# A change to a kernel

A Trainium2 kernel in Tile. Each change is traced through the code before it is run; then its result is given, and at the end why.

## The inputs

From the reference program:

~~~python
D_MODEL = 1024
BATCH = 1
SEQ = 1024
DEPTH = 2
GRID_W = 64
CTX_LEN = 256
N_EVEN = (DEPTH + 1) // 2
N_ODD = DEPTH // 2
N_MOD = 6
EPS = 1e-6
ROPE_THETA = 10000.0
BLOCK = 128
NEG_INF = -1e30
CONV_A_DIM = D_MODEL // 2
CONV_A_WIDTH = 31
WIN_HEADS = 8
WIN_KV_HEADS = 2
WIN_HEAD_DIM = 64
WINDOW = 128
LRU_DIM = D_MODEL // 2
LRU_BLOCKS = 8
LRU_BLOCK_DIM = LRU_DIM // LRU_BLOCKS
LRU_CONV_WIDTH = 4
LRU_C = 8.0
MLA_HEADS = 8
MLA_Q_RANK = 384
MLA_KV_RANK = 256
MLA_NOPE = 64
MLA_ROPE = 32
MLA_V = 64
FFN_DIM = 2816
FFN_CONV_WIDTH = 3
AB_IN = 2 * CONV_A_DIM + (WIN_HEADS + 2 * WIN_KV_HEADS) * WIN_HEAD_DIM
AB_OUT = CONV_A_DIM + WIN_HEADS * WIN_HEAD_DIM
CD_IN = 2 * LRU_DIM + MLA_Q_RANK + MLA_KV_RANK + MLA_ROPE
CD_OUT = LRU_DIM + MLA_HEADS * MLA_V
kernel_name = "hybrid_prefix_dit_block"
~~~

The reference program's inputs, by name, type and shape:

~~~text
x: float32 [1, 1024, 1024]
c: float32 [1, 1024]
ctx: float32 [1, 256, 1024]
c_ctx: float32 [1024]
w_mod: float32 [2, 1024, 6144]
b_mod: float32 [2, 6144]
norm_g: float32 [2, 4, 1024]
ffn_w_up: float32 [2, 1024, 5632]
ffn_conv_w: float32 [2, 3, 2816]
ffn_conv_b: float32 [2, 2816]
ffn_w_down: float32 [2, 2816, 1024]
ab_w_in: float32 [1, 1024, 1792]
a_conv_w: float32 [1, 31, 512]
a_conv_b: float32 [1, 512]
a_ln_g: float32 [1, 512]
a_ln_b: float32 [1, 512]
b_sink: float32 [1, 8]
ab_w_out: float32 [1, 1024, 1024]
cd_w_in: float32 [1, 1024, 1696]
lru_conv_w: float32 [1, 2, 4, 512]
lru_conv_b: float32 [1, 2, 512]
lru_gate_w: float32 [1, 2, 2, 8, 64, 64]
lru_gate_b: float32 [1, 2, 2, 512]
lru_lambda: float32 [1, 2, 512]
mla_q_norm: float32 [1, 384]
mla_w_uq: float32 [1, 384, 768]
mla_kv_norm: float32 [1, 256]
mla_w_ukv: float32 [1, 256, 1024]
cd_w_out: float32 [1, 1024, 1024]
~~~

## The kernel

This version passes the check below. Parts that the changes do not touch are left out, as marked.

~~~python
from collections import deque
from contextlib import ExitStack, contextmanager
import numpy as np
import concourse.bass as bass
import concourse.tile as tile
from concourse import mybir
from concourse._compat import with_exitstack
from concourse.masks import make_identity
F32 = mybir.dt.float32
F32R = mybir.dt.float32r
AF = mybir.ActivationFunctionType
ALU = mybir.AluOpType
AX = mybir.AxisListType
PSUM = bass.MemoryType.PSUM
DRAM = bass.MemoryType.DRAM
D = 1024
SEQ = 1024
CTX = 256
FF = 2816
NF = FF // 128
EPS = 1e-6
TOK = (512, 512, 256)
OFF = (0, 512, 1024)
GRP = 3
W3 = 1
YV = 2.5
YC = 30.0
YP2 = 18.0
LAGC = 2
GRPS = 3, 3, 3, 3, 3, 3, 1, 3
SQB = 3
P0W = "V"
YR = 6.0
YP = 18.0
YL = 1.5, 1.0, 1.5
YM = 3.0
YM0 = 4.0
YF = 6.0
O0 = "G"
MS = ((0, 5), (1, 1), (1, 0), (1, 2), (1, 4), (1, 3), (1, 5)), ()
PTAPS = 8
WS = {"p0": P0W, "o0": O0, "f0": "GV", "c0": "GV", "p1": "GV", "m1": "G", "o1": "V", "f1": "G"}
PB0 = 4
LAG0 = 3
PT0 = 5
E0 = "VSV"
PROJ0 = "g0 g1 q0 g2 q1 g3 k q23".split()
CY = 7.0
VS = (2, 2, 2, 2, 3, 3, 3, 3, 1, 1)
# ... lines 50 to 55 stand in the diff
YU = 14.0
PACE = 2.3
N0 = "SG"
QE0 = "VGG"
LY = (2.0, 1.0, 1.0, 2.0, 1.0, 1.0)
GY = 30.0, 4.0
DH = "s"
DL = "s"
QE00 = "GVV"
KE = "VV"
LY0 = 10.0
PROJ1 = "cxkgr"
ORD0 = "BABABABABB"
PO1 = (), ("n+++++nn",)
PO0 = (), (), ()
PU0 = (), (), ()
LNT = "GVV"
LNS = (), ("n+++++++", "V"), ("n+++++++", "V")
TQ = ()
GL = ()
XTS = 1
YRL = 3.0
Y0L = 1.0
TE = "VGVGVGVV"
TC = 4
YB = {2: 0, 5: 1.5}
YBL = 1.0
YBP = {2: 0, 5: 2.0}
YXO = 2.0
TH = 1
OR0 = ()
GO0 = 0, 1, 2
YPO = 0, 1
U2 = 0, 1
PU1 = (), ("n+++++nn",)
@with_exitstack
def tile_backbone(ctx: ExitStack, tc: tile.TileContext, a: dict, out: bass.AP):
    nc = tc.nc
    V, S, G, T = nc.vector, nc.scalar, nc.gpsimd, nc.tensor
    DQ = {"s": nc.sync, "a": nc.scalar, "g": nc.gpsimd}
    cst = ctx.enter_context(tc.tile_pool(name="cst", bufs=1))
    pgp = ctx.enter_context(tc.tile_pool(name="pgp", bufs=24))
    wrp = ctx.enter_context(tc.tile_pool(name="wrp", bufs=2))
    wgp = ctx.enter_context(tc.tile_pool(name="wgp", bufs=2))
    wmp = [None]
    tp = ctx.enter_context(tc.tile_pool(name="tp", bufs=2))
# ... lines 102 to 110 left out
    def nm(s):
        uid[0] += 1
        return f"{s}{uid[0]}"
    psum_pools(mm=4)
# ... lines 115 to 126 left out
    ph = [None]
# ... lines 128 to 144 left out
    def spawn(gen, key="norm"):
        flows.setdefault(key, deque()).append([gen, 0.0])
# ... lines 147 to 162 left out
    def interleave(x, y, order):
        for o in order:
            next(x if o == "A" else y, None)
        for z in (x, y):
            for _ in z:
                pass
    def bank():
        return psum["mm"].tile([128, 512], F32, tag="mm", name=nm("mm"))
# ... lines 171 to 174 left out
    def ptmp(shape, dt, s, bufs):
        return ph[0].tile(shape, dt, tag=s, name=nm(s), bufs=bufs)
# ... lines 177 to 183 left out
    def gcopy(dst, src):
        G.tensor_scalar(dst, src, 1.0, 1.0, ALU.mult, ALU.mult)
    def norm1(e, dst, src, sc):
        if e == "S":
            S.mul(dst, src, sc)
        else:
            (G if e == "G" else V).tensor_scalar(dst, src, sc, 1.0, ALU.mult, ALU.mult)
    def f32(ap):
        return ap.bitcast(F32)
# ... lines 193 to 220 left out
    at = {}
# ... lines 222 to 226 left out
    def params(r, st):
        n = 0
        for key, ap in rows[r]:
            nc.scalar.dma_start(st[n:n + ap.shape[0]], ap)
            n += ap.shape[0]
        yield 6.0
        ps = bank()
        T.transpose(ps[:, 0:n], st[0:n], ident[0:n, 0:n])
# ... lines 235 to 242 left out
    def load_w(src, nk, m=128):
        raw = rawp[0].tile([128, 8, 128], F32, tag="wr", name=nm("wr"), **({} if rawp[0] is wrp else {"bufs": 3}))
        nc.sync.dma_start(raw[:, 0:nk, 0:m], src)
        return raw
    def split_w(raw, nk=8, m=128, pages=False, pool=None, **kw):
        hi, lo = (page([128, 8, 128], F32R, x) if pages else (pool or wgp).tile([128, 8, 128], F32R, tag=x, name=nm(x), **kw) for x in ("wh", "wl"))
        S.copy(hi[:, 0:nk, 0:m], raw[:, 0:nk, 0:m])
        e = WS[ws[0]]
        wn[0] += 1
        (G if e[wn[0] % len(e)] == "G" else V).tensor_sub(lo[:, 0:nk, 0:m], raw[:, 0:nk, 0:m], f32(hi[:, 0:nk, 0:m]))
        return hi, lo
    third = [0, 0]
    def wcol(w, c0, m=128, pool=None, **kw):
        third[1] += 1
        if third[0] and third[1] % 3 == 0:
            pool, kw = ph[0], {"bufs": third[0]}
        nk = w.shape[0] // 128
        return split_w(load_w(w[:, c0:c0 + m].rearrange("(k p) m -> p k m", p=128), nk, m), nk, m, pool=pool, **kw)
    def gemm(ps, w, xh, xl, order=None):
        n = len(xh)
        order = order or range(n)
        for i, k in enumerate(order):
            wh, wl = w[0][:, k], w[1][:, k]
            T.matmul(ps, wh, xh[k], start=i == 0, stop=False)
            T.matmul(ps, wh, xl[k], start=False, stop=False)
            T.matmul(ps, wl, xh[k], start=False, stop=i == n - 1)
        pump(n * max(256, ps.shape[1]) / 800.0)
    def split(src, hi, lo):
        r = S.copy(hi, src)
        V.tensor_sub(lo, src, f32(hi))
        return r
    sc = cst.tile([128, 8, 32], F32, name="sc")
    G.memset(sc, 0.0)
# ... lines 276 to 279 left out
    def mods(l, idx, pre=None, pool=None):
        w = 512 if pre else (256 if pool else 128)
        def load(n, q):
            raw = (pool or wmp[0]).tile([128, 4, w], F32, tag="wm", name=nm("wm"), bufs=2)
            c0 = idx * D + n * w
            nc.sync.dma_start(raw, a["w_mod"][l, q * 512:q * 512 + 512, c0:c0 + w].rearrange("(k p) m -> p k m", p=128))
            return raw
        def fin(ps, n):
            t = tmp(w)
            (S.copy if pool else V.tensor_copy)(t, ps)
            yield YF
            pr = bank()
# ... lines 292 to 295 left out
        if pre:
            pss = [bank(), bank()]
# ... lines 298 to 307 left out
        for n in range(nn):
            ps = bank()[:, 0:w]
# ... lines 310 to 316 left out
    def mods_v(l, idx):
        nv, w = (1 if l and idx > 1 else 2), 256
        raws = deque()
        def load(i):
            raw = wmp[0].tile([128, w], F32, tag="wm", name=nm("wm"), bufs=2)
            n, k = divmod(i, 8)
            nc.sync.dma_start(raw, a["w_mod"][l, k * 128:k * 128 + 128, idx * D + n * w:idx * D + n * w + w])
            raws.append(raw)
        load(0)
        for i in range(32):
# ... lines 327 to 329 left out
            raw, (n, k) = raws.popleft(), divmod(i, 8)
            if k == 0:
                acc = wmp[0].tile([128, nv, w], F32, tag="wa", name=nm("wa"), bufs=1)
            for v in range(nv):
                if k == 0:
                    V.tensor_scalar(acc[:, v], raw, sc[:, k, v:v + 1], None, ALU.mult)
                else:
                    V.scalar_tensor_tensor(acc[:, v], raw, sc[:, k, v:v + 1], acc[:, v], ALU.mult, ALU.add)
# ... lines 338 to 340 left out
            pr = bank()
# ... lines 342 to 353 left out
    def mod_pages(l, idx):
        res = []
        for k in range(8):
            res.append(page([128, 1024], F32, "wm"))
# ... lines 358 to 363 left out
    def rstd_y(acc, n, d):
        nt = n // 128
        pc = bank()
        for t in range(nt):
            for i, s in enumerate(acc):
                T.matmul(pc[:, t:t + 1], s[:, t * 128:t * 128 + 128], ones[:, 0:1], start=i == 0, stop=i == len(acc) - 1)
        st = tp.tile([128, 3, 4], F32, tag="rst", name=nm("rst"), bufs=3)
        v, y, q = (st[:, j, 0:nt] for j in range(3))
        V.tensor_scalar(v, pc[:, 0:nt], 1.0 / d, EPS, ALU.mult, ALU.add)
        V.tensor_scalar(y.bitcast(I32), v.bitcast(I32), -0.5, 1597463007.0, ALU.mult, ALU.add)
        for _ in range(3):
# ... lines 375 to 384 left out
    def rstd_b(dg, n):
        pb = bank()[:, 0:n]
        T.matmul(pb, ones, dg.rearrange("p t m -> p (t m)"), start=True, stop=True)
        return pb
    class Sq:
        def __init__(self, n, plan="n+++++++", eng="G"):
            self.n, self.acc, self.plan, self.eng, self.i = n, [], plan, V if eng == "V" else G, 0
        def add(self, src):
# ... lines 393 to 396 left out
            if new:
                self.acc.append(t)
            else:
                self.eng.tensor_add(self.acc[-1], t, self.acc[-1])
    def rstd(sq, d, res, yr=YR):
        dg = rstd_a(sq.acc, sq.n, d)
        yield yr
        res.append(rstd_b(dg, sq.n))
    def prenorm(l, g, xs, si, gi, hs, sq=None, dg=None, yb=0):
# ... lines 406 to 416 left out
        h = acts(g, 8, F32R, "hh"), acts(g, 8, F32R, "hl")
        for i in range(8):
# ... lines 419 to 424 left out
            else:
                S.activation(t, t, AF.Identity, bias=sh)
                S.copy(h[0][i], t)
                G.tensor_sub(h[1][i], t, f32(h[0][i]))
# ... lines 429 to 431 left out
    def postnorm(l, g, ys, sq, gi, xs, nx=None, yb=0):
# ... lines 433 to 435 left out
        for i in range(8):
            t = tmp(n)
            V.scalar_tensor_tensor(t, ys[i], mcol(l, gi, i, g), r[0], ALU.mult, ALU.mult)
            (G if yb and i in GL else V).tensor_add(xs[i], xs[i], t)
# ... lines 440 to 444 left out
    def update(l, g, ys, sq, gi, after=None, store=True, nxt=None, hs=None, plan=()):
# ... lines 446 to 462 left out
    def x_store(g, xs, after=None):
# ... lines 464 to 467 left out
    def x_new(g):
        w = 2 if g < 2 else 4
        xpages[g] = [page([128, w, TOK[g]], F32, "x") for _ in range(8 // w)]
        return [xpages[g][i // w][:, i % w] for i in range(8)]
    def x_load(g, after=None):
# ... lines 473 to 477 left out
    def x_raw(g):
# ... lines 479 to 481 left out
        for t in range(TOK[g] // 128):
            r = page([128, D], F32, "xr")
            nc.sync.dma_start(r, src[t0 + t * 128:t0 + t * 128 + 128])
            raws.append(r)
        return raws
    def x_in(g, raws):
        xs, sq = x_new(g), Sq(TOK[g])
        for i in range(8):
            ps = bank()
            for t, r in enumerate(raws):
                T.transpose(ps[:, t * 128:t * 128 + 128], r[:, i * 128:i * 128 + 128], ident)
            (S.copy if i % 2 else V.tensor_copy)(xs[i], ps[:, 0:TOK[g]])
# ... lines 494 to 502 left out
    def outproj(w, cat, g, make, plan=lambda g: (), order=None):
        n = TOK[g]
        ys, sq = make(g), Sq(n, *plan(g))
        for o in range(8):
            wt = wcol(w, o * 128)
            ps = bank()[:, 0:n]
            gemm(ps, wt, *cat[g], order)
            last = S.copy(ys[o], ps)
# ... lines 511 to 514 left out
    CW, UW = SEQ + 15 + CTX, SEQ + 15 + CTX + 30
    COFF = (0, 512, SEQ + 15)
    def mixer0(hs, nxt, xs0):
        w = a["ab_w_in"][0]
        pc = ph[0]
        rcos, rsin = pc.tile([128, 1024], F32, name="rcos", bufs=1), pc.tile([128, 1024], F32, name="rsin", bufs=1)
        protr = pc.tile([128, 3, 128], F32R, name="protr", bufs=1)
        with tc.tile_pool(name="m0a", bufs=1) as pa:
            prep = proj0(hs, w, pa, rcos, rsin, protr, xs0)
        psum_side("big", 2)
        cat = Lazy()
        with tc.tile_pool(name="m0b", bufs=1) as pb:
            attn0(pb, *prep, cat)
        ws[0] = "o0"
        with tc.tile_pool(name="m0o", bufs=8 * len(YPO)) as po:
            for i, g in enumerate(GO0):
                if i < 2:
                    spawn(cat.load(GO0[i + 1]), "cat")
                ys, sq, last = outproj(a["ab_w_out"][0], cat, g, (lambda g: [po.tile([128, 512], F32, tag="y", name=nm("y")) for _ in range(8)]) if g in YPO else (lambda g: acts(g, 8, F32, "y")), lambda g: PO0[g], range(7, -1, -1) if g in OR0 else None)
                drain("cat")
# ... lines 535 to 539 left out
    def proj0(hs, w, pa, rcos, rsin, protr, xs0):
        def conv(i, U):
# ... lines 542 to 544 left out
            S.activation(A, U[:, 15:15 + CW], AF.Identity, scale=wc(15), bias=cols("acb", i))
# ... lines 546 to 548 left out
            for c in range(nch):
                for k in pt[c::nch]:
                    P = pa.tile([128, CW], F32, tag="cp", name=nm("cp"), bufs=2)
                    G.tensor_scalar(P, U[:, k:k + CW], wc(k), 1.0, ALU.mult, ALU.mult)
                    if B is not None:
                        G.tensor_add(P, P, B)
                    B = P
# ... lines 556 to 562 left out
        st = pa.tile([128, CW], F32, tag="cp", name=nm("par"), bufs=2)
        for r in range(1, 5):
            spawn(params(r, st[:, r * 128 - 128:r * 128]), "par")
# ... lines 566 to 570 left out
        def glu(i):
            U = pa.tile([128, UW], F32, tag="u", name=nm("u"), bufs=2)
            for o in (0, SEQ + 15, UW - 15):
                G.memset(U[:, o:o + 15], 0.0)
            wt = wcol(w, 512 + i * 128)
            for g in range(3):
                ps = bank()[:, 0:TOK[g]]
# ... lines 578 to 582 left out
            for g in range(3):
                ps = bank()[:, 0:TOK[g]]
# ... lines 585 to 591 left out
        def kvproj():
# ... lines 593 to 595 left out
            wk, wv = wcol(w, 1536), wcol(w, 1664)
            for g in range(3):
                n = TOK[g]
                ps = bank()[:, 0:n]
                gemm(ps, wk, *hs[g])
                if g < 2:
                    kh, kl = tmp(dt=F32R), tmp(dt=F32R)
                    split(ps, kh, kl)
                else:
                    V.tensor_copy(KFC[:, 0], ps)
                p2 = bank()[:, 0:n]
                gemm(p2, wv, *hs[g])
                S.copy(VF[:, OFF[g]:OFF[g] + n] if g < 2 else KFC[:, 1], p2)
                if g < 2:
                    pp = bank()
# ... lines 611 to 616 left out
        def kstack(kv):
            for src, (h0, l0) in ((KF, KH[kv]), (KFC[:, 0], (KH[2][:, kv, 0], KH[2][:, kv, 1]))):
                p0 = 64 * kv
                src = src[p0:p0 + 64]
                for q0 in (p0, 64 - p0):
                    S.copy(h0[q0:q0 + 64], src)
                for q0 in (0, 64):
                    (V if KE[kv] == "V" else G).tensor_sub(l0[q0:q0 + 64], src, f32(h0[p0:p0 + 64]))
        def vstack(VP, VC):
            for g in range(3):
                nt = TOK[g] // 128
                vs = VF[:, OFF[g]:OFF[g] + 512] if g < 2 else KFC[:, 1]
                pt = bank()
                for t in range(nt):
                    T.transpose(pt[:, t * 128:t * 128 + 128], vs[:, t * 128:t * 128 + 128], ident)
                S.copy(VC if g == 2 else VP[:, g * 512:g * 512 + 512], pt[:, 0:TOK[g]])
        def qstack(i, res):
            QX = [V if e == "V" else G for e in (QE0 if i else QE00)]
            RAW = [(page([128, 1024], F32R, "sraw"), ptmp([128, 256], F32R, "srawc", 4)) for _ in range(2)]
            ROT = [page([128, 1024], F32R, "srot") for _ in range(2)]
            res[i] = RAW, ROT
            for g in range(3):
# ... lines 639 to 642 left out
                for j in range(2):
                    p0 = 64 * j
                    S.copy(dst[j][p0:p0 + 64], src[p0:p0 + 64])
                    QX[0].tensor_sub(dst[j][64 - p0:128 - p0], src[p0:p0 + 64], f32(dst[j][p0:p0 + 64]))
                yield 4.0
                if g < 2:
                    pp = bank()
# ... lines 650 to 656 left out
                    for j in range(2):
                        p0 = 64 * j
                        r = ROT[j][:, OFF[g]:OFF[g] + n]
                        S.copy(r[p0:p0 + 64], m1[p0:p0 + 64])
# ... lines 661 to 663 left out
        def stacks():
            KH.extend([page([128, 1024], F32R, "k") for _ in range(2)] for _ in range(2))
            KH.append(page([128, 2, 2, 256], F32R, "kc"))
            spawn(qstack(0, qs), "q")
            kstack(0)
        def qproj(*ii):
            wts = [wcol(w, 1024 + i * 128) for i in ii]
            for g in range(3):
                for i, wt in zip(ii, wts):
                    ps = bank()[:, 0:TOK[g]]
# ... lines 674 to 679 left out
        for k, step in enumerate(PROJ0):
            if 1 <= k <= 3:
                spawn(mods(0, 1 + k, None, pa), "bg")
            if step[0] == "g":
                glu(int(step[1]))
            elif step[0] == "q":
                qproj(*(int(q) for q in step[1:]))
# ... lines 687 to 692 left out
    def attn0(pc, KH, KC, vstack, kstack, qstack, qs, cat):
        msk = pc.tile([128, 1152], F32, name="msk")
        nc.scalar.dma_start(msk, a["win_mask"])
        sink = pc.tile([128, 8], F32, name="sink")
        nc.scalar.dma_start(sink, a["b_sink"].to_broadcast([128, 8]))
        nsink = pc.tile([128, 8], F32, name="nsink")
        V.tensor_scalar_mul(nsink, sink, -1.0)
        cath, catl = [[], [], []], [[], [], []]
        def load(g):
# ... lines 702 to 707 left out
            e = V if LNT[g] == "V" else G
# ... lines 709 to 712 left out
            pm = bank()[:, 0:n]
# ... lines 714 to 723 left out
            for i in range(4):
                S.activation(cs[i], cs[i], AF.Silu, scale=cols("alg", i), bias=cols("alb", i))
# ... lines 726 to 728 left out
            for i in range(4):
# ... lines 730 to 732 left out
                S.copy(h4[i], cs[i])
                G.tensor_sub(l4[i], cs[i], f32(h4[i]))
            cat[g] = h4 + cath[g], l4 + catl[g]
        cat.load = load
        def scores(i, b, RAW, ROT, res):
            kv = i // 2
            pair = pc.tile([128, 1282], F32, tag="p", name=nm("p"), bufs=PB0).rearrange("p (j n) -> p j n", j=2)
            mx = pc.tile([128, 2], F32, tag="mx", name=nm("mx"), bufs=4)
            nmx = pc.tile([128, 2], F32, tag="nmx", name=nm("nmx"), bufs=4)
            den = pc.tile([128, 2], F32, tag="den", name=nm("den"), bufs=4)
            ss = []
            for j in range(2):
# ... lines 745 to 759 left out
                if j == 0:
                    gcopy(pair[:, :, n], sink[:, 2 * i:2 * i + 2])
                    res += [[pair[:, j] for j in range(2)], kt]
                V.tensor_tensor_reduce(out=pair[:, j, 0:n], in0=s[:, 512 - nw:768], in1=mk, op0=ALU.add, op1=ALU.max, scale=1.0, scalar=-3.0e38, accum_out=mx[:, j:j + 1])
# ... lines 764 to 766 left out
            for j in range(2):
                S.activation(pair[:, j, 0:n + 1], pair[:, j, 0:n + 1], AF.Exp, bias=nmx[:, j:j + 1], accum_out=den[:, j:j + 1])
                yield
            V.reciprocal(den, den)
            for j in range(2):
                norm1(N0[j], pair[:, j, 0:n], pair[:, j, 0:n], den[:, j:j + 1])
        pos = {}
        def pv(i, b, ps, kt, ofs, g):
            v0 = 64 * (i // 2)
            if ofs == 0:
                pos[i, g] = bank()
            po = pos[i, g]
            prev = None
            def mms():
                ks, pts = prev
                for k, t in enumerate(ks):
                    src, o = (VP, t * 128 + v0) if t < 8 else (VC, t * 128 - 1024 + v0)
                    for j in range(2):
                        T.matmul(po[64 * j:64 * j + 64, ofs:ofs + 128], src[:, o:o + 64], pts[:, k * 256 + j * 128:k * 256 + j * 128 + 128], start=t == kt[0], stop=t == 9)
            for o in range(0, len(kt), 2):
                ks = kt[o:o + 2]
                pt = bank()
# ... lines 789 to 791 left out
                pts = pc.tile([128, 512], F32, tag="pt", name=nm("pt"), bufs=PT0)
                n = 256 * len(ks)
                {"S": S.copy, "V": V.tensor_copy, "G": gcopy}[E0[o // 2]](pts[:, 0:n], pt[:, 0:n])
# ... lines 795 to 800 left out
            if ofs + 128 == TOK[g]:
                split(po[:, 0:TOK[g]], cath[g][i], catl[g][i])
        VC = pc.tile([128, 256], F32, name="vc")
        VP = page([128, 1024], F32, "vp")
        vstack(VP, VC)
        pend = deque(iter(()) for _ in range(LAG0))
        for i in range(4):
# ... lines 808 to 814 left out
            for b in range(10):
# ... lines 816 to 820 left out
                if b == 1 and i == 3:
                    spawn(load(0), "cat")
                res = []
                interleave(scores(i, b, RAW, ROT, res), pend.popleft(), ORD0)
                pend.append(pv(i, b, res[0], res[1], (b % 4) * 128, g))
                pump(4.0)
            drain("q")
        for p in pend:
            for _ in p:
                pass
        drain("cat")
# ... lines 832 to 838 left out
    def rot_w(dst, src):
        d = dst.rearrange("p k (a b c) -> p k a b c", a=2, b=2)
        s = src.rearrange("p k (a b c) -> p k a b c", a=2, b=2)
        for k in range(dst.shape[1]):
            G.tensor_scalar(d[:, k, :, 0], s[:, k, :, 1], -1.0, 1.0, ALU.mult, ALU.mult)
            gcopy(d[:, k, :, 1], s[:, k, :, 0])
    def lru_setup(pc):
        GW = [page([128, 8, 128], F32, "gw") for _ in range(2)]
        for d in range(2):
            G.memset(GW[d], 0.0)
# ... lines 849 to 852 left out
        e, z, z2, p = (pc.tile([128, 8], F32, name=nm("sp"), tag=f"sp{q}", bufs=1) for q in range(4))
        S.activation(e, lam, AF.Abs)
        S.activation(e, e, AF.Exp, scale=-1.0)
# ... lines 856 to 866 left out
        sp = pc.tile([128, 2, 8], F32, name="sp8", bufs=1)
        V.tensor_scalar(sp[:, 0], p, 8.0, None, ALU.mult)
        V.tensor_scalar(sp[:, 1], p, -8.0, None, ALU.mult)
        tiny = pc.tile([128, 1], F32, name="tiny", bufs=1)
        V.memset(tiny, 1e-34)
        return GW, sp, tiny
    def lru(todo, x5, GW, sp, tiny, done):
# ... lines 874 to 876 left out
        def taps(i):
            XB = x5("xb", 1)
            for o in (0, 1027, 1286):
                G.memset(XB[:, o:o + 3], 0.0)
# ... lines 881 to 884 left out
            for d in range(2):
                x = x5("xc", 4)[:, 0:XW]
                XC.append(x)
# ... lines 888 to 896 left out
        for i in range(4):
# ... lines 898 to 902 left out
            R, I, TT = ([x5(n, 2)[:, 0:XW] for _ in range(2)] for n in ("r", "i", "tt"))
            for d in range(2):
# ... lines 905 to 907 left out
                for q, dst in ((0, R[d]), (1, I[d])):
                    for g in range(3):
                        ps = bank()[:, 0:TOK[g]]
                        T.matmul(ps, GW[d][:, q * 4 + i], seg(x, g), start=True, stop=True)
                        last = S.activation(seg(dst, g), ps, AF.Sigmoid, bias=cols("lgb", (d * 2 + q) * 4 + i))
                    yield LY[1]
                G.tensor_mul(I[d], I[d], x)
            for d in range(2):
                c0 = d * 4 + i
                last = gate(S.activation(TT[d], R[d], AF.Tanh, scale=sp[:, 0, c0:c0 + 1]), last)
            if i + 1 in todo:
                XN = yield from taps(i + 1)
            yield LY[2]
            for d in range(2):
                c0 = d * 4 + i
                gate(S.activation(R[d], R[d], AF.Exp, scale=sp[:, 1, c0:c0 + 1]), last)
            A2 = XC
            for d in range(2):
                last = S.activation(A2[d], R[d], AF.Square)
                V.scalar_tensor_tensor(TT[d], A2[d], 1.0, TT[d], ALU.add, ALU.mult)
            yield LY[3]
            for d in range(2):
                gate(S.activation(TT[d], TT[d], AF.Sqrt, bias=tiny), last)
            yield LY[4]
            for d in range(2):
                V.tensor_mul(TT[d], TT[d], I[d])
                st = (lambda t, p, q: t[:, p:q][:, ::-1]) if d else (lambda t, p, q: t[:, p:q])
                V.tensor_tensor_scan(st(A2[d], 1027, XW), st(R[d], 1027, XW), st(TT[d], 1027, XW), 0.0, ALU.mult, ALU.add)
                init = A2[d][:, 1027:1028] if d else A2[d][:, XW - 1:XW]
                V.tensor_tensor_scan(st(A2[d], 0, 1024), st(R[d], 0, 1024), st(TT[d], 0, 1024), init, ALU.mult, ALU.add)
                yield LY[5]
            G.tensor_add(A2[0][:, 0:1024], A2[0][:, 0:1024], A2[1][:, 0:1024])
            DQ[DH].dma_start(hsd[:, i], A2[0][:, 0:1024])
            done(i, "h")
    def mixer1(hs, nxt):
        pc = ph[0]
        w = a["cd_w_in"][0]
        tab = pc.tile([128, 1024], F32, name="tab", bufs=1)
        nc.scalar.dma_start(tab[64:96], a["rope2_s"][64:96])
        nc.scalar.dma_start(tab[96:128], a["rope2_c"][96:128])
        KR = pc.tile([128, 1280], F32, name="kr", bufs=1)
        G.memset(KR[64:128], 0.0)
        G.memset(KR[96:97, 0:SEQ], -1.0)
        wv = []
        psum_side("ca", 1)
        with tc.tile_pool(name="m1a", bufs=1) as pa:
            proj1(hs, w, pa, tab, KR, wv)
        with tc.tile_pool(name="m1b", bufs=1) as pb:
            cat = mla(pb, tab, KR, wv)
        ws[0] = "o1"
        with tc.tile_pool(name="m1o", bufs=8) as po:
            for g in range(2):
                if g < 1:
                    spawn(cat.load(1), "cat")
                ys, sq, last = outproj(a["cd_w_out"][0], cat, g, lambda g: acts(g, 8, F32, "y") if g else [po.tile([128, 512], F32, tag="y", name=nm("y")) for _ in range(8)], lambda g: PO1[g])
                drain("cat")
                spawn(update(1, g, ys, sq, 2, last, True, (1, 3, 4), nxt, PU1[g]))
            pumping[0] = True
            while (1, 0) not in posted:
                advance(flows["norm"])
            pumping[0] = False
    def proj1(hs, w, pa, tab, KR, wv):
        def x5(s, n):
            return pa.tile([128, 1289], F32, tag=s, name=nm(s), bufs=n)
        def normed(nt, gs, c0, dst, key, d):
            drain("nrm")
            sq = [Sq(TOK[g]) for g in gs]
            for i in range(nt):
                wt = wcol(w, c0 + i * 128)
                for g in gs:
                    n = TOK[g]
                    ps = bank()[:, 0:n]
                    gemm(ps, wt, *hs[g])
                    t = tmp(n)
                    V.tensor_copy(t, ps)
                    nc.sync.dma_start(dst[:, i, OFF[g]:OFF[g] + n], t)
                    sq[g].add(t)
            def fin():
                yield KY[0]
                for g in gs:
                    n = TOK[g]
                    r = []
                    yield from rstd(sq[g], d, r)
                    for i in range(nt):
                        t = tmp(n)
                        nc.sync.dma_start(t, dst[:, i, OFF[g]:OFF[g] + n])
                        V.scalar_tensor_tensor(t, t, cols(key, i), r[0], ALU.mult, ALU.mult)
                        nc.sync.dma_start(dst[:, i, OFF[g]:OFF[g] + n], t)
                    yield KY[1]
            spawn(fin(), "nrm")
        def gated(i, key):
            ready.setdefault(i, set()).add(key)
            if len(ready[i]) < 2:
# ... lines 1001 to 1015 left out
        def p_xb():
            for gs in ((0, 1), (2,)):
                for i in range(4):
                    wt = wcol(w, i * 128)
                    for g in gs:
                        n = TOK[g]
                        ps = bank()[:, 0:n]
# ... lines 1023 to 1027 left out
                        todo.add(i)
        def p_cq():
            normed(3, (0, 1), 1024, cqd, "qn", 384)
        def p_kv():
            normed(2, (0, 1, 2), 1408, kvd, "kvn", 256)
        def p_kr():
            wkr = load_w(w[:, 1664:1696].rearrange("(k p) m -> p k m", p=128), 8, 32)
            stg = wrp.tile([128, 8, 128], F32, tag="wr", name=nm("stg"))
            G.memset(stg[:, :, 0:64], 0.0)
            gcopy(stg[:, :, 96:128], wkr[:, :, 0:32])
            rot_w(stg[:, :, 64:96], wkr[:, :, 0:32])
            wt = split_w(stg)
            for g in range(3):
                n = TOK[g]
                ps = bank()[:, 0:n]
                gemm(ps, wt, *hs[g])
                sl = slice(OFF[g], OFF[g] + n)
                if g < 2:
                    t = tmp(n)
                    t2 = tmp(n)
                    V.tensor_mul(t[64:96], ps[64:96], tab[64:96, sl])
                    V.tensor_mul(t2[64:96], ps[96:128], tab[96:128, sl])
                    V.tensor_add(KR[64:96, sl], t[64:96], t2[64:96])
                else:
                    V.tensor_copy(KR[96:128, sl], ps[96:128])
        def p_gt():
            for i in range(4):
                if i == VW:
                    raw = wrp.tile([128, 8, 128], F32, tag="wr", name=nm("wr"))
                    src = a["mla_w_ukv"][0].rearrange("(k p) (h t m) -> t p k h m", p=128, t=2, m=64)
                    for k in range(2):
                        nc.sync.dma_start(raw[:, 4 * k:4 * k + 4].rearrange("p a (h m) -> p (a h) m", m=64), src[1, :, k])
                    wv.extend(split_w(raw, pages=True))
                wt = wcol(w, 512 + i * 128)
                for g in range(2):
                    ps = bank()
                    gemm(ps, wt, *hs[g])
                    t = tmp()
                    S.activation(t, ps, AF.Gelu_apprx_tanh)
                    DQ[DL].dma_start(cld[:, i, OFF[g]:OFF[g] + 512], t)
                gated(i, "g")
        for p in PROJ1:
            {"x": p_xb, "c": p_cq, "k": p_kv, "r": p_kr, "g": p_gt}[p]()
        drain("lru")
        drain("nrm")
    def mla(pc, tab, KR, wv):
        ws[0] = "m1"
        ckv = []
        for g in range(3):
            n = TOK[g]
            h, l = acts(g, 2, F32R, "kvh"), acts(g, 2, F32R, "kvl")
            for i in range(2):
                t = tmp(n)
                nc.sync.dma_start(t, kvd[:, i, OFF[g]:OFF[g] + n])
                last = split(t, h[i], l[i])
                if g == GK:
                    after = last
            ckv.append((h, l))
        NK = 3
        K = []
        for _ in range(NK):
            kh, kl, kc = page([128, 1024], F32R, "kh"), page([128, 1024], F32R, "kl"), pc.tile([128, 2, 256], F32R, tag="kc", name=nm("kc"), bufs=NK)
            if not K:
                split(KR[64:128, 0:SEQ], kh[64:128], kl[64:128])
                split(KR[64:128, SEQ:], kc[64:128, 0], kc[64:128, 1])
            else:
                for dst, src in zip((kh, kl, kc), K[0]):
                    gcopy(dst[64:128], f32(src[64:128]))
            K.append((kh, kl, kc))
        cq, cqp = [], [[page([128, 1024], F32R, nm_) for nm_ in ("cqh", "cql")] for _ in range(3)]
        for g in range(2):
            sl = slice(OFF[g], OFF[g] + 512)
            for i in range(3):
                t = tmp()
                nc.sync.dma_start(t, cqd[:, i, sl])
                split(t, cqp[i][0][:, sl], cqp[i][1][:, sl])
            cq.append(([c[0][:, sl] for c in cqp], [c[1][:, sl] for c in cqp]))
        def kseg(h, g):
            kh, kl, kc = K[h % NK]
            return (kh[:, OFF[g]:OFF[g] + 512], kl[:, OFF[g]:OFF[g] + 512]) if g < 2 else (kc[:, 0], kc[:, 1])
        wuq = a["mla_w_uq"][0].rearrange("(k p) (h m) -> h p k m", p=128, m=96)
# ... lines 1109 to 1134 stand in the diff
            G.tensor_sub(lo, raw, f32(hi))
            return hi, lo
        def w_load(h):
            rk = None
            if h % 2 == 0:
                rk = wrp.tile([128, 8, 128], F32, tag="wr", name=nm("wr"))
                for k in range(2):
                    nc.sync.dma_start(rk[:, k].rearrange("p (h m) -> p h m", h=2), wukv[0, :, k, h:h + 2])
            raw = load_w(wuq[h], 3, 96)
            yield
            wk = split_s(rk[:, 0:2], "wk", None if h else after) if rk is not None else None
            stg = wrp.tile([128, 8, 128], F32, tag="wr", name=nm("stg"))[:, 0:3]
            gcopy(stg[:, :, 0:64], raw[:, 0:3, 0:64])
            gcopy(stg[:, :, 96:128], raw[:, 0:3, 64:96])
            rot_w(stg[:, :, 64:96], raw[:, 0:3, 64:96])
            W[h] = wk, split_s(stg, "wq", None if h else after)
            yield
        def k_piece(h, g):
            ps = bank()[:, 0:TOK[g]]
            gemm(ps, W[h][0], *ckv[g])
            for j in range(2):
                kh, kl = kseg(h + j, g)
                S.copy(kh[0:64], ps[64 * j:64 * j + 64])
                V.tensor_sub(kl[0:64], ps[64 * j:64 * j + 64], f32(kh[0:64]))
        def q_piece(h, g):
            if g == 0:
                Q[h] = [page([128, 1024], F32R, "q") for _ in range(3)]
            sl = slice(OFF[g], OFF[g] + 512)
            ps = bank()
            gemm(ps, W[h][1], *cq[g])
            q, t, t2 = tmp(), tmp(), tmp()
            S.copy(q, ps)
            V.tensor_mul(t[64:96], q[64:96], tab[64:96, sl])
            V.tensor_mul(t2[64:96], q[96:128], tab[96:128, sl])
            V.tensor_add(q[64:96], t[64:96], t2[64:96])
            yield
            qh, ql, qc = (x[:, sl] for x in Q[h])
            S.copy(qh, q)
            V.tensor_sub(qc, q, f32(qh))
            G.tensor_sub(ql, q, f32(qh))
            yield
        def guard(h, g):
            qh, ql, _ = Q[h]
            kh, _, kc = K[h % NK]
            mt = pc.tile([128, 4, 3], F32, tag="mt", name=nm("mt"), bufs=2)
# ... lines 1180 to 1182 left out
                    ps = psum["sx"].tile([128, 512], F32, tag="sx", name=nm("sx"))
                    T.matmul(ps, qh[0:96, q0:q0 + 128], kh[0:96, 512 * s:512 * s + 512], start=True, stop=True)
                    V.tensor_reduce(out=mt[:, b, s:s + 1], in_=ps, op=ALU.max, axis=AX.X)
                    yield
                if b % 2 == 0:
                    pc_ = psum["sx"].tile([128, 512], F32, tag="sx", name=nm("sx"))
                T.matmul(pc_[:, 256 * (b % 2):256 * (b % 2) + 256], qh[:, q0:q0 + 128], kc[:, 0], start=True, stop=True)
                if b % 2:
                    V.tensor_reduce(out=mt[:, b - 1:b + 1, 2], in_=pc_.rearrange("p (b n) -> p b n", b=2), op=ALU.max, axis=AX.X)
                    yield
            mm_ = pc.tile([128, 4], F32, tag="mm4", name=nm("mm4"), bufs=2)
            V.tensor_reduce(out=mm_, in_=mt, op=ALU.max, axis=AX.X)
            yield
            ps = bank()
            T.transpose(ps[0:4, 0:128], mm_, ident)
            m4 = pc.tile([4, 128], F32R, tag="m4", name=nm("m4"), bufs=2)
            V.tensor_copy(m4, ps[0:4, 0:128])
            for b in range(4):
                q0 = OFF[g] + b * 128
                nc.sync.dma_start(f32(ql[96:97, q0:q0 + 128]), f32(m4[b:b + 1]))
            guarded.add((h, g))
        def lead(h):
            while now[0] < h - 1:
                yield
            if h % 2 == 0:
                for g in range(3):
                    k_piece(h, g)
                    yield
            yield from q_piece(h, 0)
            yield from guard(h, 0)
            yield from q_piece(h, 1)
            if h < 7:
                yield from w_load(h + 1)
            yield from guard(h, 1)
        def leads():
            yield from w_load(0)
            for h in range(8):
                yield from lead(h)
        def head(h, g):
            qh, ql, qc = (x[:, OFF[g]:OFF[g] + 512] for x in Q[h])
            kh, kl, kc = K[h % NK]
# ... lines 1224 to 1231 stand in the diff
                    a_, b_ = kh[:, t * 128:t * 128 + 128], kl[:, t * 128:t * 128 + 128]
                    T.matmul(st, b_[0:96], qh[0:96], start=True, stop=False)
                    T.matmul(st, a_[0:96], qh[0:96], start=False, stop=False)
                    T.matmul(st, a_[0:97], ql[0:97], start=False, stop=True)
                else:
                    a_, b_ = kc[:, 0, (t - 8) * 128:(t - 7) * 128], kc[:, 1, (t - 8) * 128:(t - 7) * 128]
                    T.matmul(st, b_, qh, start=True, stop=False)
# ... lines 1239 to 1247 stand in the diff
                yield
            for t in range(10 - PVD, 10, 2):
                pv(t)
                pv(t + 1)
                yield
            rs = pc.tile([128, 512], F32, tag="rs", name=nm("rs"), bufs=2)
            p0 = 64 * (h % 2)
            V.reciprocal(rs[p0:p0 + 64], po[64 - p0:128 - p0])
            yield
            V.tensor_mul(att[h // 2][p0:p0 + 64, OFF[g]:OFF[g] + 512], po[p0:p0 + 64], rs[p0:p0 + 64])
            if h % 2 and g:
                nc.sync.dma_start(attd[:, h // 2], att[h // 2])
        W, att, guarded, now = {}, {}, set(), [0]
        side = leads()
        psy[0].close()
        psum_pools(sx=2, st=2, po=2, mm=2)
        v_all(side)
        tail = iter(())
        done = 0.0
        for h in range(8):
            now[0] = h
            if h % 2 == 0:
                att[h // 2] = page([128, 1024], F32, "att")
            for g in range(2):
                while (h, g) not in guarded:
                    next(side, None)
                cur = head(h, g)
# ... lines 1275 to 1280 stand in the diff
                        next(side, None)
                    pump(1.2)
                tail = cur
        for _ in tail:
            pass
        drain("mul")
        psum_pools(mm=4)
        psum_side("big", 2)
        cat = Lazy()
        def load(g):
            sl = slice(OFF[g], OFF[g] + 512)
            ch, cl = acts(g, 8, F32R, "ch"), acts(g, 8, F32R, "cl")
            for i in range(8):
                t = tmp()
                nc.sync.dma_start(t, cld[:, i, sl] if i < 4 else attd[:, i - 4, sl])
                S.copy(ch[i], t)
                G.tensor_sub(cl[i], t, f32(ch[i]))
                if g and i % 2:
                    yield 3.0
            cat[g] = ch, cl
        cat.load = load
        spawn(load(0), "cat")
        drain("cat")
        return cat
    wdd = drp.tile([NF, 2, 128, 8, 128], F32, name="wdd")
    def ffn(l, zp, hs, gs, early=None, done=None, tail=None):
        wu, wd = a["ffn_w_up"][l], a["ffn_w_down"][l]
        ctxp = gs == (2,)
        n = CTX if ctxp else SEQ
        ys = {}
        sqs = {g: Sq(TOK[g]) for g in gs}
        if tail is not None:
            sqs[gs[-1]] = Sq(TOK[gs[-1]], *TQ)
        zs, wds = {}, {}
        lastup = None
        def cv(dst, srcs, k, d):
            for i, src in enumerate(srcs):
                o = i * 512
                m = min(512, n - o) if len(srcs) > 1 else n
                lo, hi = max(0, o - d), min(n, o + m - d)
                V.scalar_tensor_tensor(dst[:, lo:hi], src[:, lo + d - o:hi + d - o], k, dst[:, lo:hi], ALU.mult, ALU.add)
# ... lines 1322 to 1327 left out
        def glu(j, ps, pu):
            nonlocal lastup
            ga = zp.tile([128, n], F32, tag="ga", name=nm("ga"), bufs=2)
            for i, p in enumerate(ps):
                S.activation(ga[:, i * 512:i * 512 + p.shape[1]], p, AF.Identity, scale=cols(f"fcw{l}", NF + j), bias=cols(f"fcb{l}", j))
# ... lines 1333 to 1339 left out
            split(ga, zh, zl)
            zs[j] = (zh, zl)
        def up(j):
            wts = weights(j)
            pss = [bank2() for _ in range(2)]
# ... lines 1345 to 1349 left out
        def up2():
            w0 = weights(0)
            p0 = [bank2() for _ in range(2)]
            for half in range(2):
                gemm(p0[half][:, 0:512], w0[half], *hs[0])
            w1 = weights(1, ph[0])
            p1 = [[bank()] for _ in range(2)]
# ... lines 1357 to 1361 left out
            for half in range(2):
                p1[half].append(bank())
                gemm(p1[half][1], w1[half], *hs[1])
            glu(1, *p1)
        def down(j0, j1):
            for j in range(j0, j1):
                wds[j] = split_w(load_w(wd[j * 128:j * 128 + 128].rearrange("p (o m) -> p o m", m=128), 8), pool=ph[0])
# ... lines 1369 to 1371 left out
            for g in gs:
# ... lines 1373 to 1377 left out
                for c in range(8):
                    ps = bank()[:, 0:TOK[g]]
                    for j in range(j0, j1):
                        wh, wl = wds[j][0][:, c], wds[j][1][:, c]
                        zh, zl = (z[:, o:o + TOK[g]] for z in zs[j])
                        T.matmul(ps, wh, zh, start=j == j0, stop=False)
                        T.matmul(ps, wh, zl, start=False, stop=False)
                        T.matmul(ps, wl, zh, start=False, stop=j == j1 - 1)
                    pump((j1 - j0) * TOK[g] / 800.0)
                    if j0 == 0:
                        S.copy(ys[g][c], ps)
# ... lines 1389 to 1399 left out
        if ctxp:
            sums = [bank2() for _ in range(2)]
            def up_c(j):
                wts = weights(j)
                ps = bank()
# ... lines 1405 to 1407 left out
            def down_c(j):
                wh, wl = wdl.popleft()
                zh, zl = zs[j]
                for c in range(8):
                    ps = sums[c // 4][:, c % 4 * 256:c % 4 * 256 + 256]
                    T.matmul(ps, wh[:, c], zh, start=j == 0 and c % 2 == 0, stop=False)
                    T.matmul(ps, wh[:, c], zl, start=False, stop=False)
                    T.matmul(ps, wl[:, c], zh, start=False, stop=j == NF - 1 and c % 2 == 1)
                pump(8 * 256 / 800.0)
            wdl = deque()
            def parts(j):
                w = [ph[0].tile([128, 8, 128], F32R, tag=x, name=nm(x)) for x in ("wh", "wl")]
                for q in range(2):
                    nc.sync.dma_start(f32(w[q]), wdd[j, q])
                wdl.append(w)
            for j in range(NF):
                if j >= LAGC - 1:
                    parts(j - LAGC + 1)
# ... lines 1426 to 1428 left out
            for j in range(NF - LAGC, NF):
                if j + 1 < NF:
                    parts(j + 1)
                down_c(j)
            ys[2] = acts(2, 8, F32, "acc")
            for c in range(8):
                S.copy(ys[2][c], sums[c // 4][:, c % 4 * 256:c % 4 * 256 + 256])
# ... lines 1436 to 1452 left out
    def x_out(g, xs):
        for t in range(TOK[g] // 128):
            o = page([128, D], F32, "xo")
            for hh in range(2):
                ps = bank()
                for i in range(4):
                    T.transpose(ps[:, i * 128:i * 128 + 128], xs[hh * 4 + i][:, t * 128:t * 128 + 128], ident)
                (S.copy if hh else V.tensor_copy)(o[:, hh * 512:hh * 512 + 512], ps)
            nc.sync.dma_start(out[0, OFF[g] + t * 128:OFF[g] + t * 128 + 128], o)
    def tail_out(l, g, gi, zp):
        nt = TOK[g] // 128
        _, after = yield
        xs = x_load(g, after)
        xt, gy, pg = [], [], [[], []]
        def turn_x():
            yield 4.0
            for t in range(nt):
                xt.append(page([128, D], F32, "xt"))
                for hh in range(2):
                    ps = bank()
                    for i in range(4):
                        T.transpose(ps[:, i * 128:i * 128 + 128], xs[hh * 4 + i][:, t * 128:t * 128 + 128], ident)
                    (S.copy if hh or XTS else V.tensor_copy)(xt[t][:, hh * 512:hh * 512 + 512], ps)
                yield 4.0
        def turn_y(hh, t, ps):
            for i in range(4):
                T.transpose(ps[:, i * 128:i * 128 + 128], gy[hh * 4 + i][:, t * 128:t * 128 + 128], ident)
            pg[hh].append(ps)
        spawn(turn_x(), "tail")
        while True:
# ... lines 1483 to 1487 left out
            gy.append(gp[:, c % 2])
# ... lines 1489 to 1496 left out
        for t in range(nt):
            turn_y(1, t, bank())
        n = 0
        for t in range(nt):
            for hh in range(2):
# ... lines 1502 to 1504 left out
                else:
                    tt = tmp()
                    S.activation(tt, pg[hh][t], AF.Identity, scale=y[:, t:t + 1])
                    G.tensor_add(x, tt, x)
# ... lines 1509 to 1513 left out
    def phase(name, n):
        return tc.tile_pool(name=name, bufs=n)
# ... lines 1516 to 1532 left out
    with tc.tile_pool(name="m0", bufs=3) as ph[0]:
# ... lines 1534 to 1544 left out
    with tc.tile_pool(name="f0", bufs=GRP) as ph[0]:
        with tc.tile_pool(name="z0", bufs=GRP + 1) as zp, tc.tile_pool(name="wmp", bufs=2) as wmp[0]:
# ... lines 1547 to 1551 left out
        with tc.tile_pool(name="z0c", bufs=GRP + 1) as zp, tc.tile_pool(name="wmp", bufs=2) as wmp[0]:
# ... lines 1553 to 1559 left out
    with tc.tile_pool(name="m1", bufs=2) as ph[0]:
        mixer1(h1, nxt)
    ws[0] = "f1"
    with tc.tile_pool(name="f1", bufs=GRP) as ph[0], tc.tile_pool(name="z1", bufs=GRP + 1) as zp:
# ... lines 1564 to 1567 left out
def _consts():
# ... lines 1569 to 1571 left out
    def tab(dim):
# ... lines 1573 to 1586 left out
    c64, s64 = tab(64)
    c32, s32 = tab(32)
# ... lines 1589 to 1628 left out
~~~

## The check

Each version is built for the chip and then run in the instruction-level simulator with its race detector on. The run must end, and the outputs must be finite and agree with the reference within bounds. A version can fail by a data race, a semaphore race, a deadlock, NaN or inf, wrong values, a read of memory that it has not written, or a refusal by the build. The simulator fills memory that was never written with NaN and refuses most reads of bytes that still belong to an earlier tile. Tile gives a tile its slot at its first write; tiles of one tag take their slots in the order in which the code first writes them, while other ready work may be reordered; a deadlock over slots is found when the kernel is built. The race detector takes semaphore waits and drains, with what follows from them, as order. Queue order serves between TensorE's matmuls and transposes, except in the row-tile case below; on another engine it does not order a compute instruction's write after an earlier compute instruction's read, whatever the distance. It also counts as data races, when nothing orders them, two engines on one PSUM bank and 32-partition quadrant, reads included; two matmuls from different row tiles of one tiling mode into one bank and quadrant; and two Pool instructions in which different Q7 cores both read or both write the same 16 partitions, the cores being counted from each operand's start partition. A wait on an engine's compute instruction covers its earlier compute instructions. Most reads of SBUF or PSUM bytes last written under another tensor's name are refused, padding included.

## Change 1, to the kernel above

~~~diff
--- before.py
+++ after.py
@@ -50,6 +50,8 @@
 GK = 1
 PVD = 4
 PB1 = 6
+PVV = 3, 7
+V2 = (), (), (0, 1), (2,), (3, 4), (5,), (6, 7), (8,), (9,), ()
 VW = 3
 KY = 3.0, 8.0
 CW0 = 2
@@ -1109,26 +1111,30 @@
         wukv = a["mla_w_ukv"][0].rearrange("(k p) (h t m) -> t p k h m", p=128, t=2, m=64)
         scale = float(96 ** -0.5)
         Q = {}
-        VA = pc.tile([128, 10, 4, 3, 64], F32, name="va")
-        for t in range(10):
-            G.memset(VA[:, t, :, 1], 1.0)
+        VA = [[pc.tile([128, 10, 3, 64], F32R, name="va" + x) for x in "hl"] for _ in range(2)]
+        for v in VA:
+            for x in range(2):
+                for t in range(10):
+                    G.memset(f32(v[x][:, t, 1]), 1.0 - x)
+        def v_tile(t, hf):
+            g, o = t // 4, (t % 4) * 128
+            ps = bank()[:, 0:256]
+            for k in range(2):
+                rh, rl = (x[:, 4 * k + 2 * hf:4 * k + 2 * hf + 2].rearrange("p a m -> p (a m)") for x in wv)
+                ch, cl = ckv[g][0][k][:, o:o + 128], ckv[g][1][k][:, o:o + 128]
+                T.matmul(ps, ch, rh, start=k == 0, stop=False)
+                T.matmul(ps, ch, rl, start=False, stop=False)
+                T.matmul(ps, cl, rh, start=False, stop=k == 1)
+            for j in range(2):
+                split(ps[:, 128 * j:128 * j + 128].rearrange("p (b m) -> p b m", b=2), *(v[:, t, ::2] for v in VA[j]))
         E = pc.tile([128, 128], F32R, name="gd")
         G.memset(f32(E), 0.0)
         G.memset(f32(E[96:97]), -1.0)
         def v_all(side):
-            wh, wl = wv
             for t in range(10):
                 for _ in range(VS[t]):
                     next(side, None)
-                g, o = t // 4, (t % 4) * 128
-                ps = bank()
-                for k in range(2):
-                    rh, rl = (x[:, 4 * k:4 * k + 4].rearrange("p a m -> p (a m)") for x in (wh, wl))
-                    ch, cl = ckv[g][0][k][:, o:o + 128], ckv[g][1][k][:, o:o + 128]
-                    T.matmul(ps, ch, rh, start=k == 0, stop=False)
-                    T.matmul(ps, ch, rl, start=False, stop=False)
-                    T.matmul(ps, cl, rh, start=False, stop=k == 1)
-                (S.copy if t % 2 else V.tensor_copy)(VA[:, t, :, ::2], ps.rearrange("p (a b m) -> p a b m", b=2, m=64))
+                v_tile(t, 0)
         def split_s(raw, key, after=None):
             hi, lo = (pc.tile([128, raw.shape[1], 128], F32R, tag=key + x, name=nm(key), bufs=1) for x in "hl")
             gate(S.copy(hi, raw), after)
@@ -1224,8 +1230,15 @@
             po = psum["po"].tile([128, 512], F32, tag="po", name=nm("po"))
             P = []
             def pv(t):
-                v = VA[:, t, h // 2, h % 2:h % 2 + 2].rearrange("p b m -> p (b m)")
-                T.matmul(po, v, P[t], start=t == 0, stop=t == 9)
+                lo, hi = P[t]
+                vh, vl = (v[:, t, h % 2:h % 2 + 2].rearrange("p b m -> p (b m)") for v in VA[h // 2 % 2])
+                T.matmul(po, vh, hi, start=t == 0, stop=False)
+                T.matmul(po, vl, hi, start=False, stop=False)
+                T.matmul(po, vh, lo, start=False, stop=t == 9)
+            def parts(t):
+                p, hi = P[t]
+                S.copy(hi, f32(p))
+                (V if t in PVV else G).tensor_sub(p, f32(p), f32(hi))
             for t in range(10):
                 st = psum["st"].tile([128, 512], F32, tag="st", name=nm("st"))
                 if t < 8:
@@ -1239,9 +1252,15 @@
                     T.matmul(st, a_, qh, start=False, stop=False)
                     T.matmul(st, a_, qc, start=False, stop=False)
                     T.matmul(st, E, ql, start=False, stop=True)
-                p = pc.tile([128, 512], F32, tag="p", name=nm("p"), bufs=PB1)
-                S.activation(p, st, AF.Exp, scale=scale)
-                P.append(p)
+                p = pc.tile([128, 512], F32R, tag="p", name=nm("p"), bufs=PB1)
+                S.activation(f32(p), st, AF.Exp, scale=scale)
+                if t % 2 == 0:
+                    pair = wgp.tile([128, 8, 128], F32R, tag="wl" if t % 4 else "wh", name=nm("ph")).rearrange("p (t a) m -> p t (a m)", t=2)
+                P.append((p, pair[:, t % 2]))
+                if t:
+                    parts(t - 1)
+                if t == 9:
+                    parts(9)
                 if t % 2 and t > PVD:
                     pv(t - PVD - 1)
                     pv(t - PVD)
@@ -1275,6 +1294,9 @@
                 for t in range(10):
                     next(cur)
                     next(tail, None)
+                    if (h, g) == (4, 0):
+                        for v in V2[t]:
+                            v_tile(v, 1)
                     done += PACE
                     while done >= 1:
                         done -= 1
~~~

### Trace

1. The diff, hunk by hunk.
   - Constants `PVV` and `V2` are added.
   - `VA` changes from one F32 tile `[128, 10, 4, 3, 64]` to a nested list of four F32R tiles `[128, 10, 3, 64]` from `pc`, with memsets of their middle blocks. A new `v_tile(t, hf)` takes a 256-column slice of a `bank()` and writes hi/lo into `VA`.
   - `v_all` now calls `v_tile(t, 0)`.
   - `pv` issues three matmuls instead of one; a new `parts(t)` splits `p` on S and V/G.
   - `p` becomes F32R, and a `pair` tile is drawn from `wgp`, tags `wh`/`wl`.
   - During head (4, 0), `v_tile(v, 1)` is called per `V2[t]`.

2. Space of `VA`. Before: 10·4·3·64·4 = 30720 bytes per partition. After, if all four tiles had their own room: 4·10·3·64·4 = 30720. Growth is nil, so no sum is needed.

3. Indices of `v_tile`. `wv` holds `[128, 8, 128]` with index 4k + a, a being the head pair. With `hf` = 0 the slice is 4k..4k+1, and with `hf` = 1 it is 4k+2..4k+3: 2·128 = 256 columns, matching `ps` of 256. For j = 0 the columns 0..127 become `(b m)` = 2×64, and `v[:, t, ::2]` selects blocks 0 and 2 of three, also 2×64. Shapes agree. V and S read PSUM and write SBUF, and each split has one PSUM input, which is legal.

4. Layout for the heads. `VA[h // 2 % 2]` gives pairs 0, 2 to set 0 and pairs 1, 3 to set 1. `h % 2:h % 2 + 2` selects (value, ones) or (ones, value). The hi tile's middle is `1.0 - 0`, the lo tile's is `1.0 - 1` = 0. The denominator is therefore the sum of hi plus lo of `p`, each once. The algebra holds.

5. Is the second half in time for head 4? In head (4, 0), `V2` issues tiles 0, 1 at t = 2, tile 2 at t = 3, 3 and 4 at t = 4, 5 at t = 5, 6 and 7 at t = 6, 8 at t = 7 and 9 at t = 8. `pv(0)` and `pv(1)` come at t = 5, `pv(2)`/`pv(3)` at t = 7, `pv(4)`/`pv(5)` at t = 9, the rest in the tail. Each tile precedes its read. The tail of head (3, 1) reads set 1: `pv(6)`, `pv(7)` run at t = 0 and `pv(8)`, `pv(9)` at t = 1, before the first overwrite at t = 2. Order in the code is right.

6. Slots of `wgp`, two per tag. A head takes `wh` at t = 0, 4, 8 and `wl` at t = 2, 6. The pair of t = 8 is first written by `parts(8)` at t = 9 and needs the slot of t = 0, whose readers `pv(0)`, `pv(1)` were issued at t = 5. The next head's `wh` of t = 0 reuses the slot of t = 4, read by `pv(4)`, `pv(5)` at t = 9. Its `wh` of t = 4 reuses that of t = 8, whose readers run in the tail at t = 1. The `wl` pairs follow likewise. No printed line in the head loop draws `wgp` otherwise: `split_s` uses `pc`. This closes.

7. Slots of `p`, `PB1` = 6. At t = 6 the slot of `p(0)` is needed; `pv(0)` was issued at t = 5. At t = 8, `p(2)`, read at t = 7. In the next head, `p(2)` needs `p(6)`, read by the tail at t = 0. It closes. `parts` writes `p` in place after S has read it; Tile tracks both, and both operands carry the tile's own name.

8. PSUM. `v_tile` uses one `mm` bank of two and releases it after its splits; `po` takes 30 accumulating matmuls, `start` at t = 0 only on the first and `stop` on the last. No second group shares the `po` bank.

9. Tags of the four `VA` tiles. The line is `pc.tile([128, 10, 3, 64], F32R, name="va" + x) for x in "hl"] for _ in range(2)`. No `tag` and no `bufs` is given. `pc` here is `tc.tile_pool(name="m1b", bufs=1)`. Do the two trips of `range(2)` get separate room? Tile shares `bufs` slots among tiles of one tag, and an untagged tile takes its tag from its name. Trip 0 creates `vah`, `val`; trip 1 creates `vah`, `val` again. The passing code fits that reading: untagged tiles such as `rcos`, `rsin`, `tab`, `kr` and `gd` bear distinct constant names, and repeated tiles such as those with `tag=f"sp{q}"` or `tag=key + x` state a tag and a count. If the tag came from the variable `VA` instead, all four would share one slot, which is worse.

10. Running that out. The first writes are memsets, in the order `VA[0][0]`, `VA[0][1]`, `VA[1][0]`, `VA[1][1]`. `VA[0][0]` takes the single slot of `vah`. `VA[1][0]`'s first memset needs that slot back, hence every accessor of `VA[0][0]` finished. Those accessors include `pv` of heads 0, 1, 4 and 5, and `v_tile(t, 1)` at head 4.

11. Can reordering finish those accessors first? `v_tile(t, 0)` for j = 1 writes `VA[1]`, and heads 2 and 3 read it in `pv`. The `po` tag has two slots, first written in code order: head 4's `po` tile comes after those of heads 2 and 3, whose first matmul needs `VA[1]`. So head 4's `pv` waits for heads 2 and 3, these wait for `VA[1]`, and `VA[1]` waits for the release of `VA[0]`, which waits for head 4. The circle closes on every schedule.

12. Page life. `wv` holds two of the 24 `pgp` pages and is now read until head 4 instead of ending with `v_all`. The count depends on `acts`, whose lines are left out, so nothing is settled; pressure there would also appear as a slot deadlock.

13. Weighing. The arithmetic, head-order and PSUM places and the slots of `wgp` and `p` close. The repeated names in a one-buffer pool make a slot cycle that no order of instructions escapes, and it is met while the kernel is built, before any value is computed. The forecast is a deadlock over slots; the remaining doubt is whether the builder gives repeated names separate slots.

Verdict before the run: it deadlocks (chance of passing: 12 in 100).

### Result

The version deadlocked.

~~~text
DeadlockException: Deadlock detected!
Tile vah_15571 (needed by I-15593, InstMemset from kernel.py::1118) is waiting for a slot of tag 'vah' (without tag= or offset=, a tile's tag is its name) of pool 'm1b' (bufs=1); all of that tag's slots are held by vah_15569.
Tile val_15572 (needed by I-15603, InstMemset from kernel.py::1118) is waiting for a slot of tag 'val' (without tag= or offset=, a tile's tag is its name) of pool 'm1b' (bufs=1); all of that tag's slots are held by val_15570.
Tile wq2709_15881 (needed by I-15883, InstTensorCopy from kernel.py::1140) is waiting for a slot of tag 'wqh' of pool 'm1b' (bufs=1); all of that tag's slots are held by wq2668_15648.
Tile wr2785_16163 (needed by I-16164, InstDMACopy from kernel.py::247) is waiting for a slot of tag 'wr' of pool 'wrp' (bufs=2); all of that tag's slots are held by stg2708_15872, wr2784_16160.
Tile wk2790_16176 (needed by I-16178, InstTensorCopy from kernel.py::1140) is waiting for a slot of tag 'wkh' of pool 'm1b' (bufs=1); all of that tag's slots are held by wk2665_15635.
Tile mm2674_15696 (needed by I-15697, InstMatmult from kernel.py::268) is waiting for a slot of tag 'mm' of pool 'mm2662' (bufs=2); all of that tag's slots are held by mm2670_15652, mm2673_15685.
If the tiles on a line above must be live at the same time, raise bufs= for their tag or give some of them another tag.
  line 1647, in kernel: with tile.TileContext(nc) as tc:
~~~

## Why change 1 failed

Another version passed the same check. Against the failing version (the hunks that bear on the fault; 5 others are left out):

~~~diff
--- before.py
+++ after.py
@@ -1111,7 +1111,7 @@
         wukv = a["mla_w_ukv"][0].rearrange("(k p) (h t m) -> t p k h m", p=128, t=2, m=64)
         scale = float(96 ** -0.5)
         Q = {}
-        VA = [[pc.tile([128, 10, 3, 64], F32R, name="va" + x) for x in "hl"] for _ in range(2)]
+        VA = [[pc.tile([128, 10, 3, 64], F32R, name=f"va{x}{i}") for x in "hl"] for i in range(2)]
         for v in VA:
             for x in range(2):
                 for t in range(10):
~~~

The fault is in `VA = [[pc.tile([128, 10, 3, 64], F32R, name="va" + x) for x in "hl"] for _ in range(2)]`. The name does not depend on the outer trip, so four tiles carry two names. The message states the rule: without `tag=` or `offset=` a tile's tag is its name. `pc` is pool `m1b` with `bufs=1`, so each name has one slot for two tiles that are live together.

The memsets, `G.memset(f32(v[x][:, t, 1]), 1.0 - x)`, run over set 0 first. `vah_15569` and `val_15570` take the slots; set 1's first memsets, I-15593 and I-15603, wait for `vah_15571` and `val_15572`. Set 0 is released only after its last reader, `pv` of heads 4 and 5. Before that, `v_tile(t, 0)` must write set 1 in its j = 1 trip, and `pv` of heads 2 and 3 must read it. The `mm`, `wq`, `wk` and `wr` lines are likely the work queued behind this; the message does not tie them together.

The repair's `name=f"va{x}{i}"` gives four names and hence four slots. That removes the cycle itself. Room for them is 4·7680 = 30720 bytes per partition, the same as the old `VA`. The repair's other hunks are not printed here; they are not needed to explain these two lines.

On a chip. The build stops while the instructions are being ordered, so no program exists and nothing reaches a chip.

The trace in hindsight. Step 9 decided it: repeated untagged names in a one-buffer pool; steps 10 and 11 ran the cycle that the first two lines report. The result settles step 9's doubt: the tag is the name, not the variable `VA`.

Step 2 holds under the condition it states, that all four tiles have their own room. Under step 9's rule that condition fails: the failing version reserves two slots, 15360 bytes, against 30720 before, so space is not the fault either way.

The printed lines give 256 columns, `V2` ahead of each `pv`, and `wgp` and `p` slots freed in time. Step 12 rested on the left-out lines of `acts` and settled nothing; the message names no `pgp` tag.

To carry over. When one untagged tile becomes several made in a comprehension, check that the name varies with every loop variable: in a `bufs=1` SBUF pool such as `m1b`, tiles of one name without `tag=`, `offset=` or a `bufs=` of their own share one slot, and two that must live together deadlock the build.
